# A change to a kernel

A Trainium2 kernel in raw Bass. Each change is traced through the code before it is run; then its result is given, and at the end why.

## The inputs

From the reference program:

~~~python
D_MODEL = 1024
BATCH = 1
SEQ = 1024
DEPTH = 1
CHUNK = 64
D_MIX = D_MODEL
M_HEADS = 4
M_WIDTH = D_MIX // 2
M_HEAD_DIM = M_WIDTH // M_HEADS
CONV_K = 4
A_HEAD_DIM = 64
A_WIDTH = D_MIX - M_WIDTH
A_HEADS = A_WIDTH // A_HEAD_DIM
A_KV_HEADS = 2
A_GROUPS = A_HEADS // A_KV_HEADS
WINDOW = 128
W_CHUNKS = WINDOW // CHUNK
REL_BUCKETS = 32
REL_MAX_DIST = 128
N_GROUPS = 4
EXPERTS_PER_GROUP = 4
N_EXPERTS = N_GROUPS * EXPERTS_PER_GROUP
TOP_K_INNER = 2
D_EXPERT = 512
RMS_EPS = 1e-6
PROJ_SIZES = (M_WIDTH, M_WIDTH, M_WIDTH, M_WIDTH, M_HEADS, M_HEADS,
              A_WIDTH, A_KV_HEADS * A_HEAD_DIM, A_KV_HEADS * A_HEAD_DIM)
PROJ_WIDTH = sum(PROJ_SIZES)
F_GATE_OFFSET = 4 * M_WIDTH + M_HEADS
kernel_name = "hymba_mlstm_swa_sink_hier_moe"
_drawn_inputs = setup_inputs
def setup_inputs(seed: int = 0) -> dict:
    key = jax.random.key(seed)
    ks = jax.random.split(key, 20)
    f32 = jnp.float32
    nrm = lambda k, shape, sc: jax.random.normal(k, shape, f32) * sc
    b_in = nrm(ks[2], (DEPTH, PROJ_WIDTH), 0.02)
    b_in = b_in.at[:, F_GATE_OFFSET:F_GATE_OFFSET + M_HEADS].add(jnp.linspace(3.0, 6.0, M_HEADS))
    return {
        "x": nrm(ks[0], (BATCH, SEQ, D_MODEL), 1.0),
        "norm_mix": 1.0 + nrm(ks[1], (DEPTH, D_MODEL), 0.02),
        "w_in": nrm(ks[3], (DEPTH, D_MODEL, PROJ_WIDTH), D_MODEL ** -0.5),
        "b_in": b_in,
        "conv_qk": nrm(ks[4], (DEPTH, CONV_K, 2 * M_WIDTH), CONV_K ** -0.5),
        "mlstm_norm": 1.0 + nrm(ks[5], (DEPTH, M_WIDTH), 0.02),
        "sinks": nrm(ks[6], (DEPTH, A_HEADS), 0.5),
        "rel_bias": nrm(ks[7], (REL_BUCKETS, A_HEADS), 0.5),
        "w_out": nrm(ks[8], (DEPTH, D_MIX, D_MODEL), D_MIX ** -0.5),
        "norm_ffn": 1.0 + nrm(ks[9], (DEPTH, D_MODEL), 0.02),
        "w_grp": nrm(ks[10], (DEPTH, D_MODEL, N_GROUPS), D_MODEL ** -0.5),
        "b_grp": nrm(ks[11], (DEPTH, N_GROUPS), 0.01),
        "w_er": nrm(ks[12], (DEPTH, D_MODEL, N_EXPERTS), D_MODEL ** -0.5),
        "b_er": nrm(ks[13], (DEPTH, N_EXPERTS), 0.01),
        "w_gate": nrm(ks[14], (DEPTH, N_EXPERTS, D_MODEL, D_EXPERT), D_MODEL ** -0.5),
        "w_up": nrm(ks[15], (DEPTH, N_EXPERTS, D_MODEL, D_EXPERT), D_MODEL ** -0.5),
        "w_down": nrm(ks[16], (DEPTH, N_EXPERTS, D_EXPERT, D_MODEL), D_EXPERT ** -0.5),
        "norm_final": 1.0 + nrm(ks[17], (D_MODEL,), 0.02),
    }
def setup_inputs(seed=0):
    import zlib
    import numpy as np
    out = dict(_drawn_inputs(seed))
    spreads = {}
    factors = {'mlstm_norm': 3.302,
     'sinks': 8.0,
     'b_grp': 15.47,
     'b_er': 20.486,
     'norm_final': 8.258,
     'norm_ffn': 3.346}
    for name, (base, spread) in spreads.items():
        noise = np.random.default_rng([zlib.crc32(name.encode()), seed]).standard_normal(out[name].shape)
        drawn = base * np.exp(spread * noise) if base else spread * noise
        out[name] = __import__('jax').numpy.asarray(drawn.astype(out[name].dtype))
    for name, factor in factors.items():
        out[name] = (out[name] * factor).astype(out[name].dtype)
    return out
~~~

## The kernel

This version passes the check below. Parts that the changes do not touch are left out, as marked.

~~~python
from contextlib import ExitStack
import numpy as np
import concourse.bass as bass
from concourse import mybir
P = 128
S = 1024
D = 1024
NT = S // P
KD = D // P
H = 4
QC = 64
NQ = S // QC
A_PAIRS = 4
NE = 16
# ... lines 15 to 17 left out
MAXU = 23
NU = 28
COLS = 128
# ... lines 21 to 28 left out
CONST = {}
# ... lines 30 to 33 left out
    CONST[_n] = (_at, _at + _w)
# ... lines 35 to 49 left out
    put("iota", np.tile(r, (P, 1)))
# ... lines 51 to 64 left out
def build(nc, x, norm_mix, w_in, b_in, conv_qk, mlstm_norm, sinks, rel_bias, w_out, norm_ffn,
          w_grp, b_grp, w_er, b_er, w_gate, w_up, w_down, norm_final, consts, out):
    fp32, f32r, i32 = mybir.dt.float32, mybir.dt.float32r, mybir.dt.int32
    ALU, ACT, AX = mybir.AluOpType, mybir.ActivationFunctionType, mybir.AxisListType
# ... lines 69 to 77 left out
    with ctx:
# ... lines 79 to 87 left out
        def at(name, offset, shape, dt=fp32):
            return nc.alloc_sbuf_tensor_at(name, shape, dt, offset=SLAB0 + offset)
# ... lines 90 to 95 left out
        ones = small("ones", [P, P])
# ... lines 97 to 111 left out
        fin = small("fin", [P, 4 * NT])
        tab = small("tab", [P, 3 * NU + 1], i32)
        idxcs = [small(f"idxc{i}", [P, 2], i32) for i in range(2)]
        idsc = small("idsc", [P, 2], i32)
# ... lines 116 to 122 stand in the diff
        GATE = H * VW
        vm_at = region(4 * NT * (GATE + 512))
        VM = at("VM", vm_at, [P, NT, GATE + 512])
        V1 = VM[:, :, 0:GATE].rearrange("p t (h w) -> p t h w", w=VW)
# ... lines 127 to 139 left out
        rowI, rowF, rowB, rowM, rowA, rowX, rowR = (
            at(n, qk_at + 4 * KB * i, [H, S])
            for i, n in enumerate(("rowI", "rowF", "rowB", "rowM", "rowA", "rowX", "rowR")))
# ... lines 143 to 154 left out
        arg, ptm, qs, kw, t1, sq, ibc = (
            at(n, akv_at + 2 * KB * i, [P, H, P])
            for i, n in enumerate(("arg", "ptm", "qs", "kw", "t1", "sq", "ibc")))
# ... lines 158 to 211 left out
        def tbuf(name, shape, dt=fp32):
            n = 4
            for s in shape[1:]:
                n *= s
            o = t_at[0]
            t_at[0] += -(-n // 32) * 32
            return at(name, o, shape, dt)
        v8 = tbuf("v8", [P, NT, 8])
        gmax = tbuf("gmax", [P, NT])
        ohs = tbuf("ohs", [P, 2, NT, NE])
        oh1, oh2 = ohs[:, 0, :, :], ohs[:, 1, :, :]
        mk = tbuf("mk", [P, NT, NE])
        cum = tbuf("cum", [P, NT + 1, NE])
        posr = tbuf("posr", [P, NT, 2])
        hii = tbuf("hii", [P, NT, 2], i32)
        lowf = tbuf("lowf", [P, NT, 2])
        colf = tbuf("colf", [P, NT, 2])
        tie = tbuf("tie", [P, 4])
        pen = tbuf("pen", [P, 4])
        tie16 = tbuf("tie16", [P, NE])
        elm = tbuf("elm", [P, NE])
        best = tbuf("best", [P, 3])
        prod = tbuf("prod", [P, 2, EARLY, NE])
        assert t_at[0] <= hn_at + 32 * KB
        t_at[0] = hn_at + 24 * KB
        comb = tbuf("comb", [P, NT, NE])
        part = tbuf("part", [P, NT, NE])
        dgl = tbuf("dgl", [P, NT, 4])
        gm = tbuf("gm", [P, 6, NT])
        who = tbuf("who", [P, COLS // 2, 2])
        padf = tbuf("padf", [P, COLS // 2, 2])
        ecol = tbuf("ecol", [P, COLS], i32)
# ... lines 244 to 253 stand in the diff
        fjunk = at("fjunk", qk_at + 48 * KB, [P, D])
        last_tile = at("last_tile", qk_at + 52 * KB, [P, D])
        rows_ = XGS[0]
        def tile_of(i):
            return VM[:, i, 0:D] if i < NT - 1 else last_tile[:, :]
# ... lines 259 to 265 left out
        PS = ctx.enter_context(nc.psum_tensor("PS", [P, 8, 512], fp32))
        def C(name, rows=P):
            lo, hi = CONST[name]
            return cst[0:rows, lo:hi]
        ident = C("ident")
# ... lines 271 to 278 left out
        s_mln = semaphore("s_mln")
# ... lines 280 to 285 left out
        s_nfin = semaphore("s_nfin")
# ... lines 287 to 291 left out
        s_sca = semaphore("s_sca")
# ... lines 293 to 329 left out
        s_tanh = semaphore("s_tanh")
# ... lines 331 to 370 left out
        s_tab = semaphore("s_tab")
        s_idx = semaphore("s_idx")
        s_ids = semaphore("s_ids")
        s_cnt = semaphore("s_cnt")
        s_uni = semaphore("s_uni")
# ... lines 376 to 381 left out
        s_idxc = semaphore("s_idxc")
        s_gath = (semaphore("s_gath"), s_mln)
        s_xt = semaphore("s_xt")
        s_xh = semaphore("s_xh")
        s_xl = semaphore("s_xl")
# ... lines 387 to 398 left out
        s_f4 = semaphore("s_f4")
# ... lines 400 to 458 left out
        def group_lo(dve, g):
            for h in range(2):
                dve.wait_ge(s_phi, 2 * g + h + 1)
                nc.vector.tensor_tensor(WP[:, g % 2, 4 * h:4 * h + 4, 1, :], wraw[:, h, :, :],
                                        WP[:, g % 2, 4 * h:4 * h + 4, 0, :].bitcast(fp32),
                                        ALU.subtract).then_inc(s_plo, 1)
# ... lines 465 to 490 left out
        def _(sp):
# ... lines 492 to 496 left out
            for g in range(NG):
# ... lines 498 to 510 left out
                if g == 1:
                    sp.wait_ge(s_rb, 1)
                    sp.dma_start(bias_rows, rbrow[:, :].unsqueeze(1).to_broadcast([8, QC, 192])).then_inc(s_bias, 16)
# ... lines 514 to 563 left out
            def load_piece(j, e):
                w, k0 = pieces[j]
                nk, width = (4, F) if j < 4 else (2, D)
                src = w[0, bass.ds(e, 1), :, :].rearrange("e (k p) n -> p (e k) n", p=P)[:, k0:k0 + nk, :]
# ... lines 568 to 578 left out
            store_acc(sp, NT - 2)
            store_acc(sp, NT - 1)
            sp.wait_ge(s_tab, 1)
            n_loop = sp.value_load(tab[0:1, 3 * NU:3 * NU + 1], min_val=NE - 2, max_val=MAXU - 1)
# ... lines 583 to 599 stand in the diff
            sp.wait_ge(s_wused, 6 * n_loop + 4 + SPLITS)
            sp.wait_ge(s_xt, 4 * n_loop + 8)
            sp.wait_ge(s_sca, 32 * n_loop + 64)
            for i in range(NT):
                sp.dma_start(tile_of(i), acc_dram[i * P:(i + 1) * P, :]).then_inc(s_vm[i], 16)
            for i in range(NT):
                sp.wait_ge(s_f4, i + 1)
# ... lines 607 to 612 stand in the diff
            pool.wait_ge(s_pw, 1)
            for i in range(NT):
                pool.wait_ge(s_ssq, i + 1)
                nc.gpsimd.tensor_scalar(stat[:, 8 + i:9 + i], stat[:, i:i + 1], 1.0 / D, EPS,
# ... lines 617 to 620 left out
            with nc.allow_non_contiguous_dma(reason="8 sinks"):
                for j in range(2):
                    for h2 in range(2):
                        src = bass.AP(sinks.tensor, sinks.offset + 2 * j + h2, [[0, QC], [4, 2]])
# ... lines 625 to 645 left out
            for h in range(2):
                pool.dma_start(acc_dram[S + P * h:S + P * h + P, :].rearrange("p (a n) -> p a n", n=P),
                               ones[:, :].unsqueeze(1).to_broadcast([P, D // P, P])).then_inc(s_sca, 16)
            pool.wait_ge(s_idx, 1)
            def settle(col):
                nc.gpsimd.tensor_tensor(stat[:, col:col + 1], stat[:, 32:33], stat[:, 32:33], ALU.add)
            def gather_half(hf, rows, par):
                nc.gpsimd.indirect_dma_start(
                    XGS[par][:, hf, :], None, xn_dram, bass.IndirectOffsetOnAxis(ap=rows[:, hf:hf + 1], axis=0)
                ).then_inc(s_gath[par], 16)
            def scatter_half(hf):
# ... lines 657 to 666 stand in the diff
            def gather_gates(rows):
                for hf in range(2):
                    nc.gpsimd.indirect_dma_start(
                        gt[:, hf:hf + 1], None, comb_dram, bass.IndirectOffsetOnAxis(ap=rows[:, hf:hf + 1], axis=0)
                    ).then_inc(s_gate, 16)
            gather_half(0, idx, 0)
            gather_half(1, idx, 0)
# ... lines 674 to 683 stand in the diff
            n_loop = pool.value_load(tab[0:1, 3 * NU:3 * NU + 1], min_val=NE - 2, max_val=MAXU - 1)
            def unit(u, par, more=1):
                here, following = column(u), column(u + 1)
# ... lines 687 to 693 stand in the diff
                        pool.dma_start(XGS[par][0:1, 1, :], xn_dram[0:1, :]).then_inc(s_gath[par], 16)
                pool.wait_ge(s_hb, 2 * u + 2)
                nc.gpsimd.tensor_copy(gixc[:, :], gix[:, bass.ds(following, 2)]).then_inc(s_idxc, 1)
                pool.wait_ge(s_idxc, 3 * u + 2 + more)
                settle(46)
                gather_gates(gixc)
                pool.wait_ge(s_sca, 32 * u + 32)
# ... lines 701 to 707 stand in the diff
                    scatter_half(1)
                with pool.If(filled < 1):
                    pool.dma_start(acc_dram[S + P:S + P + 1, :], YB[0:1, 1, :]).then_inc(s_sca, 16)
                if more:
                    pool.wait_ge(s_gath[par], 16 * u + 64)
                    settle(42)
                pool.wait_ge(s_ye, 2 * u + 4)
                settle(45)
                scatter_half(0)
            with pool.Fori(0, MAXU - 1, 2) as u:
                with pool.If(u < n_loop):
                    unit(u, 0)
                    unit(u + 1, 1)
            unit(n_loop, 0, more=0)
            at_last = column(n_loop + 1)
            pool.wait_ge(s_sca, 32 * n_loop + 64)
            settle(47)
            nc.gpsimd.tensor_copy(idsc[:, :], ids[:, bass.ds(at_last, 2)]).then_inc(s_idxc, 1)
            nc.gpsimd.tensor_copy(idxcs[0][:, :], idx[:, bass.ds(at_last, 2)]).then_inc(s_idxc, 1)
            pool.wait_ge(s_xt, 4 * n_loop + 4)
            settle(48)
            pool.wait_ge(s_idxc, 3 * n_loop + 5)
            settle(49)
            for hf in range(2):
                nc.gpsimd.indirect_dma_start(
                    rows_[:, hf, :], None, acc_dram, bass.IndirectOffsetOnAxis(ap=idxcs[0][:, hf:hf + 1], axis=0)
                ).then_inc(s_gath[0], 16)
# ... lines 735 to 737 left out
            pool.wait_ge(s_out0, 16 * NT // 2)
            pool.wait_ge(s_out1, 16 * NT // 2)
            for n, hf in enumerate((1, 0)):
                pool.wait_ge(s_f4, NT + n + 1)
# ... lines 742 to 749 stand in the diff
            act.dma_start(nmb[:, :], bcast(norm_mix, D)).then_inc(s_nmb, 16)
            for i in range(NT):
                act.wait_ge(s_xin[i], 16)
                if i >= 1:
# ... lines 754 to 767 left out
            A(rowX[:, :], rowX[:, :], ACT.Exp, scale=-1.0).then_inc(s_lf2, 1)
# ... lines 769 to 789 left out
            A(colE[:, :, :], colE[:, :, :], ACT.Exp, scale=-1.0).then_inc(s_cole, 1)
# ... lines 791 to 794 left out
            for j in range(33):
# ... lines 796 to 809 left out
                if j % 2 == 0:
# ... lines 811 to 818 left out
                    if 1 <= c <= 8:
                        act.wait_ge(s_conv, c)
                        dst_ = (kT if c <= 4 else qT)[:, (c - 1) % 4, :]
                        A(tb[:, :], dst_, ACT.Tanh, scale=0.5).then_inc(s_tanh, 1)
# ... lines 823 to 834 left out
                if j >= 25:
# ... lines 836 to 840 left out
                    A(tb[:, 0:512].rearrange("p (a b) -> p a b", a=2), vo[:, i, :, :], ACT.Tanh,
                      scale=0.5).then_inc(s_tanh, 1)
# ... lines 843 to 861 left out
            def hi_piece(u, d):
                later, j = TURN[d] if d else (0, 0)
                act.wait_ge(s_raw[j], 16 * (u + later) + 16)
                act.wait_ge(s_wused, 6 * u + d + 1)
                A(WH[:, d % SPLITS, :], RAW[:, j, :], ACT.Copy).then_inc(s_whi, 1)
# ... lines 867 to 897 left out
            def unit(u, par):
# ... lines 899 to 901 left out
                for hf in (1, 0):
                    A(SG[:, hf, :], PS[:, 2 * hf, :], ACT.Tanh, scale=0.5).then_inc(s_th, 1)
# ... lines 904 to 911 left out
                act.wait_ge(s_sca, 32 * u + 32)
                act.wait_ge(s_dn1, u + 1)
                for half in range(2):
                    last = A(YB[:, 1, 512 * half:512 * half + 512], PS[:, 1 + 2 * half, :], ACT.Copy, scale=0.5)
                last.then_inc(s_ye, 1)
                hi_piece(u, 8)
                act.wait_ge(s_wused, 6 * u + 7 + SPLITS)
                A(YB[:, 0, :], PS[:, 4:6, :].rearrange("p a b -> p (a b)"), ACT.Copy, scale=0.5).then_inc(s_ye, 1)
                hi_piece(u, 9)
            nc.scalar.sem_inc(s_ye, 2)
            hi_piece(0, 1)
# ... lines 923 to 925 left out
            hi_piece(0, 2)
# ... lines 927 to 931 left out
            hi_piece(0, 3)
            act.wait_ge(s_tab, 1)
            n_loop = act.value_load(tab[0:1, 3 * NU:3 * NU + 1], min_val=NE - 2, max_val=MAXU - 1)
            with act.Fori(0, MAXU - 1, 2) as u:
                with act.If(u < n_loop):
                    unit(u, 0)
                    unit(u + 1, 1)
            unit(n_loop, 0)
            u = n_loop + 1
            act.wait_ge(s_wused, 6 * u + 3 + SPLITS)
            for hf in (1, 0):
                A(SG[:, hf, :], PS[:, 2 * hf, :], ACT.Tanh, scale=0.5).then_inc(s_th, 1)
            def square(c, tile):
                if c >= 1:
# ... lines 946 to 954 stand in the diff
                square(i, tile_of(i))
            for n, hf in enumerate((1, 0)):
                act.wait_ge(s_fz, NT + n + 1)
                square(NT + n, rows_[:, hf, :])
        @block.vector
        def _(dve):
            V = nc.vector
            linked = [0]
            def link(ins):
                linked[0] += 1
                ins.then_inc(s_dve, 1)
                dve.wait_ge(s_dve, linked[0])
            def four(bank):
                return PS[:, bank, :].rearrange("p (a b) -> p a b", a=4)
            V.memset(ones[:, :], 1.0).then_inc(s_set, 1)
# ... lines 970 to 975 left out
            def evac_x(i):
                for n in (2 * i, 2 * i + 1):
                    dve.wait_ge(s_xhi, n + 1)
                    k = 4 * (n % 2)
                    V.tensor_tensor(HNL[:, k:k + 4, P * i:P * i + P], four(n % 4),
                                    HNH[:, k:k + 4, P * i:P * i + P].bitcast(fp32), ALU.subtract).then_inc(s_evd, 1)
            for i in range(NT):
# ... lines 983 to 989 left out
                if i == 6:
                    dve.wait_ge(s_wgh, 1)
                    V.tensor_tensor(gate_cols(1), wg8_if, gate_cols(0).bitcast(fp32),
                                    ALU.subtract).then_inc(s_wgl, 1)
# ... lines 994 to 1037 left out
            V.tensor_tensor(colW[:, :, :], colA[:, :, :], rbc[:, :, 2 * NT:3 * NT].rearrange("p h c -> p c h"),
                            ALU.subtract).then_inc(s_col, 1)
# ... lines 1040 to 1048 left out
            def output_lo(h):
                dve.wait_ge(s_woh, h + 1)
                V.tensor_tensor(WOL[:, 2 * h:2 * h + 2, :], wout[:, 4 + 2 * h:6 + 2 * h, :],
                                WOH[h][:, :, :].bitcast(fp32), ALU.subtract).then_inc(s_wol, 1)
            def attention_lo(c):
                dve.wait_ge(s_aqh, c + 1)
                V.tensor_tensor(AQL[:, :, c, :], aqT[:, :, c, :],
                                AQH[:, c % 2, :, :].rearrange("p (k j) w -> p k (j w)", k=2).bitcast(fp32),
                                ALU.subtract).then_inc(s_aql, 1)
            for j in range(33):
# ... lines 1059 to 1074 left out
                if j % 2 == 0:
                    if c < NQ:
# ... lines 1077 to 1087 left out
                        V.tensor_tensor(smx[:, 3, :], smx[:, 1, :], nsink[:, :], ALU.subtract).then_inc(s_att1, 1)
# ... lines 1089 to 1172 left out
            def onehots(ms):
                for m in ms:
                    c, r = m // 2, m % 2
                    V.tensor_scalar(low[:, m, :], C("iota"), lowf[:, c, r:r + 1], None, ALU.is_equal)
                    V.tensor_scalar(high[:, (m + 4) % (2 * NT), :], C("iota"), colf[:, c, r:r + 1],
                                    C("tokid")[:, c:c + 1], ALU.is_equal, ALU.mult).then_inc(s_oh, 1)
# ... lines 1179 to 1263 left out
            dve.wait_ge(s_cnt, 1)
            link(V.tensor_tensor(count, PS[0:NE, 2, 0:1], C("back", NE), ALU.add))
            link(V.tensor_scalar(acu[:, 0:4], C("sizes", NE), count, None, ALU.is_lt))
            V.tensor_reduce(units, acu[:, 0:4], AX.X, ALU.add).then_inc(s_uni, 1)
            dve.wait_ge(s_ix, 1)
            V.tensor_scalar(idx[:, 0:COLS], PS[:, 1, 0:COLS], -1.0, 0.0, ALU.add, ALU.max).then_inc(s_idx, 1)
            link(V.tensor_copy(who[:, :, :], PS[:, 1, 0:COLS].rearrange("p (u h) -> p u h", h=2)))
            def lo_piece(u, d):
                dve.wait_ge(s_whi, 6 * u + d + 1)
                V.tensor_tensor(WLS[d % SPLITS][:, :], RAW[:, TURN[d][1] if d else 0, :],
                                WH[:, d % SPLITS, :].bitcast(fp32), ALU.subtract).then_inc(s_wlo, 1)
            V.tensor_tensor(dgl[:, :, :], lg[:, :, 0:4], gmax[:, :].unsqueeze(2).to_broadcast([P, NT, 4]), ALU.subtract)
            V.tensor_tensor(gm[:, 0, :], v8[:, :, 1], v8[:, :, 0], ALU.subtract).then_inc(s_d1, 1)
            dve.wait_ge(s_cnt, 2)
            link(V.tensor_copy(first, PS[0:NE, 2, 1:2]))
            link(V.tensor_tensor(last_, first, units, ALU.add))
            link(V.scalar_tensor_tensor(ends, first, float(UNIT), count, ALU.mult, ALU.add))
            V.tensor_scalar(acu[:, 0:NU], C("u", NE), last_, None, ALU.is_ge)
            V.tensor_scalar(acu[:, 2 * NU:3 * NU], C("u", NE), last_, units, ALU.is_ge, ALU.mult)
            link(V.tensor_scalar(acu[:, NU:2 * NU], C("u", NE), first, None, ALU.is_ge))
            V.scalar_tensor_tensor(acu[:, NU:2 * NU], C("u128", NE), ends, acu[:, NU:2 * NU], ALU.is_lt, ALU.mult)
            V.tensor_copy(acu[:, 3 * NU:], units).then_inc(s_uni, 1)
            dve.wait_ge(s_d2, 2)
            link(V.tensor_reduce(gm[:, 2, :], dgl[:, :, :], AX.X, ALU.add))
# ... lines 1288 to 1290 left out
            V.tensor_tensor(comb[:, :, :], oh1[:, :, :], gm[:, 4, :].unsqueeze(2).to_broadcast([P, NT, NE]), ALU.mult)
            link(V.tensor_tensor(part[:, :, :], oh2[:, :, :], gm[:, 5, :].unsqueeze(2).to_broadcast([P, NT, NE]),
                                 ALU.mult))
            V.tensor_tensor(comb[:, :, :], comb[:, :, :], part[:, :, :], ALU.add).then_inc(s_cmb, 1)
            dve.wait_ge(s_cnt, 3)
            counts = PS[:, 2, 8:8 + 3 * NU + 1]
            link(V.tensor_scalar(tab[:, 0:NU], counts[:, 0:NU], float(NE - 1), None, ALU.min))
            V.tensor_copy(tab[:, NU:2 * NU], counts[:, NU:2 * NU])
# ... lines 1299 to 1349 stand in the diff
                                            ALU.is_equal, ALU.mult))
                V.scalar_tensor_tensor(ids[:, 0:COLS].rearrange("p (u h) -> p u h", h=2), who[:, :, :], -1.0,
                                       padf[:, :, :], ALU.add, ALU.add)
                link(V.tensor_scalar(ecol[:, :], C("iota"), 1.0 / 8, 1.0 / 16 - 0.5, ALU.mult, ALU.add))
                V.memset(idx[:, COLS:], 0)
                V.memset(gix[:, COLS:], 0)
                V.tensor_scalar(ids[:, COLS:], C("spare"), -1.0, None, ALU.add)
                V.scalar_tensor_tensor(gix[:, 0:COLS], idx[:, 0:COLS], float(NE), ecol[:, :],
                                       ALU.mult, ALU.add).then_inc(s_ids, 1)
            dve.wait_ge(s_tab, 1)
            n_loop = dve.value_load(tab[0:1, 3 * NU:3 * NU + 1], min_val=NE - 2, max_val=MAXU - 1)
            def last_lo_piece(u, d):
                dve.wait_ge(s_whi, 6 * u + d)
                V.tensor_tensor(WLS[d % SPLITS][:, :], RAW[:, TURN[d][1], :],
                                WH[:, d % SPLITS, :].bitcast(fp32), ALU.subtract).then_inc(s_wlo, 1)
            def x_lo(u, g, par):
                dve.wait_ge(s_xh, 4 * u + g + 1)
                V.tensor_tensor(XL[:, par, 2 * g:2 * g + 2, :], PS[:, 6 + g % 2, :].rearrange("p (a b) -> p a b", a=2),
                                XH[:, par, 2 * g:2 * g + 2, :].bitcast(fp32), ALU.subtract).then_inc(s_xl, 1)
            def hidden_lo(u, n, hf):
                dve.wait_ge(s_hhi, 2 * u + n + 1)
                V.tensor_tensor(HL[:, :, P * hf:P * hf + P], PS[:, 7 - hf, :].rearrange("p (a b) -> p a b", a=4),
                                HH[:, :, P * hf:P * hf + P].bitcast(fp32), ALU.subtract).then_inc(s_hlo, 1)
            def unit(u, par):
                x_lo(u + 1, 0, 1 - par)
                lo_piece(u, 4)
                for n, hf in enumerate((1, 0)):
# ... lines 1377 to 1379 left out
                x_lo(u + 1, 1, 1 - par)
# ... lines 1381 to 1385 left out
                x_lo(u + 1, 2, 1 - par)
# ... lines 1387 to 1389 left out
                x_lo(u + 1, 3, 1 - par)
                lo_piece(u, 5)
                hidden_lo(u, 0, 1)
                hidden_lo(u, 1, 0)
                for d in (6, 7, 8, 9):
# ... lines 1395 to 1409 stand in the diff
                    unit(u, 0)
                    unit(u + 1, 1)
            unit(n_loop, 0)
            u = n_loop + 1
            for n, hf in enumerate((1, 0)):
# ... lines 1415 to 1427 stand in the diff
            def variance(c):
                dve.wait_ge(s_f2a, c + 1)
                V.tensor_scalar(var_of(c), sum_of(c), 1.0 / D, EPS, ALU.mult, ALU.add).then_inc(s_fv, 1)
# ... lines 1431 to 1444 stand in the diff
                else:
                    dve.wait_ge(s_wused, 6 * u + 6 + SPLITS)
# ... lines 1447 to 1452 stand in the diff
        @block.tensor
        def _(pe):
            mm, tr = nc.tensor.matmul, nc.tensor.transpose
            pe.wait_ge(s_cst, 16)
            def split3(bank, ah, al, bh, bl, start, stop):
                mm(bank, ah, bh, start=start, stop=False)
                mm(bank, ah, bl, start=False, stop=False)
                return mm(bank, al, bh, start=False, stop=stop)
            def both(bank, i, w):
                for k in range(KD):
                    mm(bank, HNH[:, k, P * i:P * i + P], w[:, k, :, :], start=(k == 0), stop=False)
                    last = mm(bank, HNL[:, k, P * i:P * i + P], w[:, k, :, :], start=False, stop=(k == KD - 1))
                return last
            def job(n):
# ... lines 1467 to 1470 left out
                if kind == "x":
                    if b == 0:
                        pe.wait_ge(s_xs, a + 1)
                    for k in range(4):
                        last = tr(bank[:, P * k:P * k + P], xs[:, a % 2, P * (4 * b + k):P * (4 * b + k) + P], ident)
# ... lines 1476 to 1505 left out
            tr(PS[:, 4, 0:45], rows45[:, :], C("ident", 45)[:, 0:45]).then_inc(s_cols_ps, 1)
            pe.wait_ge(s_relt, 16)
            mm(PS[0:8, 5, 0:192], relt[:, :], C("onehot", 32), start=True, stop=True).then_inc(s_rb_ps, 1)
# ... lines 1509 to 1631 left out
            for s in range(NT + 3):
# ... lines 1633 to 1648 left out
                if s == NT + 1:
                    nc.tensor.sem_inc(s_wused, SPLITS)
# ... lines 1651 to 1663 left out
                if s < NT:
# ... lines 1665 to 1669 left out
                    for h in range(H):
                        mm(head_ps(1, h), ptm[:, h, :], V1[:, s, h, :], start=True, stop=False)
                        last = mm(head_ps(1, h), qs[:, h, :], Cst[:, h, :], start=False, stop=True)
                    last.then_inc(s_num, 1)
                    if s < NT - 1:
                        pe.wait_ge(s_kw, s + 1)
                        for h in range(H):
                            last = mm(head_ps(2, h), kw[:, h, :], V1[:, s, h, :], start=True, stop=True)
# ... lines 1678 to 1680 left out
                if s >= 3:
# ... lines 1682 to 1684 left out
                    for k in range(KD):
                        if c == NT - 1 and k == 4:
                            pe.wait_ge(s_rte, 2 * c + 2)
                        last = mm(PS[:, logits_bank(c), 0:20], xnT[:, k, :], wr[:, k, :],
# ... lines 1689 to 1694 left out
            rank(EARLY, NT - EARLY, 3)
            mm(PS[0:NE, 2, 0:1], cum[:, NT, :], ones[:, 0:1], start=True, stop=True).then_inc(s_cnt, 1)
            tables(range(2 * EARLY, 2 * NT)).then_inc(s_ix, 1)
            pe.wait_ge(s_uni, 1)
# ... lines 1699 to 1709 stand in the diff
                        last = tr(PS[:, 6 + g % 2, UNIT * k + P * hf:UNIT * k + P * hf + P],
                                  XGS[par][:, hf, P * (2 * g + k):P * (2 * g + k) + P], ident)
                last.then_inc(s_xt, 1)
            def gate_up(par, j, slot, hf, chunks=range(4)):
# ... lines 1714 to 1727 left out
            def hidden_transposes(u, n, hf):
                pe.wait_ge(s_hb, 2 * u + n + 1)
                pe.wait_ge(s_xl, 4 * u + n + 7)
                for f in range(4):
                    last = tr(PS[:, 7 - hf, P * f:P * f + P], HB[:, hf, P * f:P * f + P], ident)
                last.then_inc(s_htt, 1)
            def last_hidden(u, n, hf):
                pe.wait_ge(s_hb, 2 * u + n + 1)
# ... lines 1736 to 1742 stand in the diff
                pe.wait_ge(s_ye, 2 * u + 1)
                for j in (1, 2):
                    if j == 2:
                        pe.wait_ge(s_xl, 4 * u + 4)
                    pe.wait_ge(s_wlo, 6 * u + j + 1)
                    with pe.If(second > 0):
                        gate_up(par, j, j, 1)
                    gate_up(par, j, j, 0).then_inc(s_wused, 1)
                    if j == 1:
                        pe.wait_ge(s_gath[1 - par], 16 * u + 48)
                    x_group(j - 1, 1 - par)
                pe.wait_ge(s_wlo, 6 * u + 4)
                with pe.If(second > 0):
                    gate_up(par, 3, 0, 1)
                pe.wait_ge(s_xl, 4 * u + 5)
                x_group(2, 1 - par)
                gate_up(par, 3, 0, 0).then_inc(s_wused, 1)
                pe.wait_ge(s_xl, 4 * u + 6)
# ... lines 1761 to 1763 left out
                with pe.If(next_second > 0):
# ... lines 1765 to 1771 left out
                with pe.If(second > 0):
# ... lines 1773 to 1777 left out
                down(4, 2, 0, 1).then_inc(s_wused, 1)
                pe.wait_ge(s_wlo, 6 * u + 7)
                with pe.If(second > 0):
                    down(5, 0, 1, 0)
# ... lines 1782 to 1789 stand in the diff
            pe.wait_ge(s_tab, 1)
# ... lines 1791 to 1805 stand in the diff
                    unit(u + 1, 1)
            unit(n_loop, 0)
            u, par = n_loop + 1, 1
            second = has_second(u)
            pe.wait_ge(s_ye, 2 * u + 1)
            pe.wait_ge(s_xl, 4 * u + 4)
            for j, slot in ((1, 1), (2, 2), (3, 0)):
                pe.wait_ge(s_wlo, 6 * u + j + 1)
                with pe.If(second > 0):
# ... lines 1815 to 1820 left out
            with pe.If(second > 0):
# ... lines 1822 to 1828 left out
            with pe.If(second > 0):
# ... lines 1830 to 1848 left out
~~~

## The check

Each version is built for the chip and then run in the instruction-level simulator with its race detector on. The run must end, and the outputs must be finite and agree with the reference within bounds. A version can fail by a data race, a semaphore race, a deadlock, NaN or inf, wrong values, a read of memory that it has not written, or a refusal by the build. The simulator fills memory that was never written with NaN and refuses most reads of bytes that still belong to an earlier tile.

## Change 1, to the kernel above

~~~diff
--- before.py
+++ after.py
@@ -116,7 +116,6 @@
         gixc = small("gixc", [P, 2], i32)
         gt = small("gt", [P, 2])
         cst_at = 0
-        tab2 = at("tab2", cst_at + 4 * (CONST["sel"][0] + 3 * (COLS + 8)), [P, 3 * NU + 1], i32)
         idx, ids, gix = (at(n, cst_at + 4 * (CONST["sel"][0] + (COLS + 8) * i), [P, COLS + 2], i32)
                          for i, n in enumerate(("idx", "ids", "gix")))
         VW = P + 1
@@ -244,10 +243,7 @@
         cs = tbuf("cs", [NE, 6])
         acu = tbuf("acu", [NE, 3 * NU + 1])
         kk_ = tbuf("kk_", [P, NU])
-        um = tbuf("um", [NU, 16])
-        uv = tbuf("uv", [NU, 3])
-        uw = tbuf("uw", [NU, NU])
-        ur = tbuf("ur", [NU, 3, NU])
+        idle_ = tbuf("idle_", [P, NU])
         assert t_at[0] <= hn_at + 28 * KB
         low = at("low", akv_at, [P, 2 * NT, P], f32r)
         high = at("high", akv_at + 8 * KB, [P, 2 * NT, P], f32r)
@@ -583,17 +579,16 @@
             sp.wait_ge(s_wlo, 1)
             load_piece(0, sp.value_load(tab[0:1, 1:2], min_val=0, max_val=NE - 1))
             sp.wait_ge(s_cmb, 1)
-            sp.wait_ge(s_tab, 2)
             sp.dma_start(comb_dram.rearrange("(t p e) o -> p t (e o)", p=P, e=NE), comb[:, :, :]).then_inc(s_cmbst, 16)
             with sp.Fori(0, MAXU - 1) as u:
                 with sp.If(u < n_loop):
-                    e1 = sp.value_load(tab2[0:1, bass.ds(u + 1, 1)], min_val=0, max_val=NE - 1)
-                    e2 = sp.value_load(tab2[0:1, bass.ds(u + 2, 1)], min_val=0, max_val=NE - 1)
+                    e1 = sp.value_load(tab[0:1, bass.ds(u + 1, 1)], min_val=0, max_val=NE - 1)
+                    e2 = sp.value_load(tab[0:1, bass.ds(u + 2, 1)], min_val=0, max_val=NE - 1)
                     for d in range(1, 7):
                         later, j = TURN[d]
                         sp.wait_ge(s_wlo, 6 * u + d + 1)
                         load_piece(j, e2 if later else e1)
-            e1 = sp.value_load(tab2[0:1, bass.ds(n_loop + 1, 1)], min_val=0, max_val=NE - 1)
+            e1 = sp.value_load(tab[0:1, bass.ds(n_loop + 1, 1)], min_val=0, max_val=NE - 1)
             for d in (1, 2, 3, 5, 6):
                 sp.wait_ge(s_wlo, 6 * n_loop + d + 1)
                 load_piece(TURN[d][1], e1)
@@ -607,6 +602,8 @@
                 sp.dma_start(out2d[i * P:(i + 1) * P, :], tile_of(i)).then_inc((s_out0, s_out1)[i % 2], 16)
             sp.wait_ge(s_out0, 16 * NT // 2)
             sp.wait_ge(s_out1, 16 * NT // 2)
+            sp.wait_ge(s_sca, 32 * n_loop + 96)
+            nc.sync.sem_inc(s_f4, 1)
         @block.gpsimd
         def _(pool):
             nc.gpsimd.memset(stat[:, 32:40], -0.5).then_inc(s_pw, 1)
@@ -657,10 +654,10 @@
                 nc.gpsimd.indirect_dma_start(
                     acc_dram, bass.IndirectOffsetOnAxis(ap=idsc[:, hf:hf + 1], axis=0), YB[:, hf, :], None,
                     compute_op=ALU.add).then_inc(s_sca, 16)
-            def column(u, tab=tab2):
+            def column(u):
                 return pool.value_load(tab[0:1, bass.ds(u + 2 * NU, 1)], min_val=0, max_val=COLS)
-            def gather(u, n, par, tab=tab2):
-                nc.gpsimd.tensor_copy(idxcs[par][:, :], idx[:, bass.ds(column(u, tab), 2)]).then_inc(s_idxc, 1)
+            def gather(u, n, par):
+                nc.gpsimd.tensor_copy(idxcs[par][:, :], idx[:, bass.ds(column(u), 2)]).then_inc(s_idxc, 1)
                 pool.wait_ge(s_idxc, n)
                 settle(41)
                 gather_half(0, idxcs[par], par)
@@ -674,10 +671,9 @@
             pool.wait_ge(s_acc, 16 * NT)
             pool.wait_ge(s_xn, NT + 1)
             pool.wait_ge(s_tab, 1)
-            gather(1, 1, 1, tab)
+            gather(1, 1, 1)
             gather_half(1, idxcs[1], 1)
             pool.wait_ge(s_ids, 1)
-            pool.wait_ge(s_tab, 2)
             pool.wait_ge(s_cmbst, 16)
             gather_gates(gix)
             pool.dma_start(nfin, bcast(norm_final, D)).then_inc(s_nfin, 16)
@@ -687,7 +683,7 @@
                 if more:
                     pool.wait_ge(s_xt, 4 * u + 4)
                     gather(u + 2, 3 * u + 2, par)
-                    second = pool.value_load(tab2[0:1, bass.ds(u + 2 + NU, 1)], min_val=0, max_val=1)
+                    second = pool.value_load(tab[0:1, bass.ds(u + 2 + NU, 1)], min_val=0, max_val=1)
                     with pool.If(second > 0):
                         gather_half(1, idxcs[par], par)
                     with pool.If(second < 1):
@@ -701,7 +697,7 @@
                 nc.gpsimd.tensor_copy(idsc[:, :], ids[:, bass.ds(here, 2)]).then_inc(s_idxc, 1)
                 pool.wait_ge(s_idxc, 3 * u + 3 + more)
                 settle(43)
-                filled = pool.value_load(tab2[0:1, bass.ds(u + NU, 1)], min_val=0, max_val=1)
+                filled = pool.value_load(tab[0:1, bass.ds(u + NU, 1)], min_val=0, max_val=1)
                 pool.wait_ge(s_ye, 2 * u + 3)
                 settle(44)
                 with pool.If(filled > 0):
@@ -742,8 +738,6 @@
                 nc.gpsimd.indirect_dma_start(
                     out2d, bass.IndirectOffsetOnAxis(ap=idsc[:, hf:hf + 1], axis=0), rows_[:, hf, :], None,
                     bounds_check=S - 1, oob_is_err=False).then_inc(s_sca, 16)
-            pool.wait_ge(s_sca, 32 * n_loop + 96)
-            settle(50)
         @block.scalar
         def _(act):
             A = nc.scalar.activation
@@ -946,9 +940,9 @@
                     act.wait_ge(s_f2a, c)
                 A(fjunk[:, :], tile, ACT.Square, accum_out=sum_of(c)).then_inc(s_f2a, 1)
             hi_piece(u, 5)
-            hi_piece(u, 6)
             for i in range(NT):
                 if i == 2:
+                    hi_piece(u, 6)
                     hidden_hi(u, 0, 1)
                     hidden_hi(u, 1, 0)
                 act.wait_ge(s_vm[i], 32)
@@ -1299,51 +1293,12 @@
             half_ = hii[:, 0, 0:1]
             link(V.tensor_scalar(half_, counts[:, 3 * NU:], 0.5, -0.75, ALU.mult, ALU.add))
             V.tensor_scalar(tab[:, 3 * NU:], half_, 2.0, None, ALU.mult)
+            V.tensor_scalar(idle_[:, :], C("u"), counts[:, 3 * NU:], float(COLS), ALU.is_ge, ALU.mult)
             link(V.scalar_tensor_tensor(kk_[:, :], counts[:, 2 * NU:3 * NU], -1.0, C("u"), ALU.mult, ALU.add))
             link(V.scalar_tensor_tensor(kk_[:, :], tab[:, 0:NU], 4.0, kk_[:, :], ALU.mult, ALU.add))
-            V.tensor_scalar(tab[:, 2 * NU:3 * NU], kk_[:, :], 2.0, float(COLS - 2), ALU.mult, ALU.min).then_inc(s_tab, 1)
-            q, rank_, a_, b_, key, fixed, pos_ = (um[:, i:i + w] for i, w in
-                                                  ((0, 4), (4, 1), (5, 1), (6, 1), (7, 1), (8, 1), (9, 1)))
-            expert_, second_, column_ = (uv[:, i:i + 1] for i in range(3))
-            number = C("tokid", NU)[:, 0:1]
-            def order_values():
-                dve.wait_ge(s_cnt, 4)
-                link(V.tensor_copy(q, PS[0:NU, 4, 0:4]))
-                V.tensor_copy(second_, q[:, 1:2]).then_inc(s_uni, 1)
-                link(V.tensor_scalar(expert_, q[:, 0:1], float(NE - 1), None, ALU.min))
-                link(V.scalar_tensor_tensor(column_, q[:, 2:3], -1.0, number, ALU.mult, ALU.add))
-                link(V.scalar_tensor_tensor(column_, expert_, 4.0, column_, ALU.mult, ALU.add))
-                link(V.tensor_scalar(pos_, number, q[:, 3:4], 1000.0, ALU.is_gt, ALU.mult))
-                link(V.tensor_tensor(column_, column_, pos_, ALU.add))
-                link(V.tensor_scalar(column_, column_, float(COLS // 2 + 1), -1.0, ALU.min, ALU.add))
-                link(V.tensor_scalar(fixed, number, -2.5, 0.0, ALU.add, ALU.min))
-                V.scalar_tensor_tensor(fixed, fixed, 100.0, pos_, ALU.mult, ALU.add)
-            def order_keys():
-                dve.wait_ge(s_cnt, 5)
-                dve.wait_ge(s_uni, 3)
-                link(V.tensor_copy(rank_, PS[0:NU, 4, 4:5]))
-                V.scalar_tensor_tensor(a_, rank_, -1.0, number, ALU.mult, ALU.add)
-                link(V.scalar_tensor_tensor(b_, rank_, 2.0, number, ALU.mult, ALU.subtract))
-                link(V.scalar_tensor_tensor(b_, b_, 1.5, second_, ALU.add, ALU.mult))
-                link(V.tensor_tensor(key, a_, b_, ALU.add))
-                link(V.tensor_tensor(key, key, fixed, ALU.add))
-                V.tensor_scalar(uw[:, :], C("ident", NU)[:, 0:NU], key, None, ALU.mult).then_inc(s_uni, 1)
-            def order_places():
-                dve.wait_ge(s_cnt, 6)
-                link(V.tensor_scalar(ur[:, 0, :], PS[0:NU, 4, 8:8 + NU], key, None, ALU.is_lt))
-                link(V.tensor_reduce(pos_, ur[:, 0, :], AX.X, ALU.add))
-                link(V.tensor_scalar(uw[:, :], C("iota", NU)[:, 0:NU], pos_, None, ALU.is_equal))
-                V.tensor_tensor(ur[:, :, :], uw[:, :].unsqueeze(1).to_broadcast([NU, 3, NU]),
-                                uv[:, :].unsqueeze(2).to_broadcast([NU, 3, NU]), ALU.mult).then_inc(s_uni, 1)
-            def ordered_table():
-                dve.wait_ge(s_cnt, 7)
-                V.tensor_copy(tab2[:, 0:2 * NU], PS[:, 5, 0:2 * NU])
-                V.tensor_copy(tab2[:, 3 * NU:], tab[:, 3 * NU:])
-                V.tensor_scalar(tab2[:, 2 * NU:3 * NU], PS[:, 5, 2 * NU:3 * NU], 2.0, None,
-                                ALU.mult).then_inc(s_tab, 1)
-            order_values()
+            link(V.tensor_tensor(kk_[:, :], kk_[:, :], idle_[:, :], ALU.add))
+            V.tensor_scalar(tab[:, 2 * NU:3 * NU], kk_[:, :], 2.0, float(COLS), ALU.mult, ALU.min).then_inc(s_tab, 1)
             lo_piece(0, 0)
-            order_keys()
             def scatter_rows():
                 link(V.scalar_tensor_tensor(padf[:, :, :], who[:, :, :], 0.0,
                                             C("spare").unsqueeze(1).to_broadcast([P, COLS // 2, 2]),
@@ -1395,15 +1350,13 @@
                     lo_piece(u, d)
             x_lo(0, 0, 0)
             x_lo(0, 1, 0)
-            order_places()
             lo_piece(0, 1)
-            x_lo(0, 2, 0)
-            x_lo(0, 3, 0)
-            ordered_table()
             scatter_rows()
             dve.wait_ge(s_ids, 1)
             dve.wait_ge(s_cmbst, 16)
             lo_piece(0, 2)
+            x_lo(0, 2, 0)
+            x_lo(0, 3, 0)
             lo_piece(0, 3)
             with dve.Fori(0, MAXU - 1, 2) as u:
                 with dve.If(u < n_loop):
@@ -1415,13 +1368,13 @@
                 dve.wait_ge(s_th, 2 * u + n + 1)
                 V.scalar_tensor_tensor(HB[:, hf, :], SG[:, hf, :], 1.0, PS[:, 2 * hf, :],
                                        ALU.add, ALU.mult).then_inc(s_sil, 1)
+            last_lo_piece(u, 5)
             dve.wait_ge(s_sil, 2 * u + 2)
             dve.wait_ge(s_gate, 32 * u + 32)
             dve.wait_ge(s_wused, 6 * u + 4 + SPLITS)
             for hf, bank in ((1, 3), (0, 1)):
                 V.scalar_tensor_tensor(HB[:, hf, :], HB[:, hf, :], gt[:, hf:hf + 1], PS[:, bank, :],
                                        ALU.mult, ALU.mult).then_inc(s_hb, 1)
-            last_lo_piece(u, 5)
             hidden_lo(u, 0, 1)
             hidden_lo(u, 1, 0)
             last_lo_piece(u, 6)
@@ -1431,14 +1384,7 @@
             def scale(c, tile):
                 dve.wait_ge(s_f3, c + 1)
                 V.scalar_tensor_tensor(tile, tile, rstd_of(c), nfin, ALU.mult, ALU.mult).then_inc(s_f4, 1)
-            dve.wait_ge(s_nfin, 16)
-            variance(0)
-            for c in range(NT):
-                if c + 1 < NT:
-                    variance(c + 1)
-                scale(c, tile_of(c))
-            dve.wait_ge(s_gath[0], 16 * n_loop + 64)
-            for n, hf in enumerate((1, 0)):
+            def last_rows(n, hf):
                 if hf:
                     dve.wait_ge(s_dn1, u + 1)
                     y = PS[:, 1:4:2, :]
@@ -1447,6 +1393,16 @@
                     y = PS[:, 4:6, :]
                 row = rows_[:, hf, :].rearrange("p (a b) -> p a b", a=2)
                 V.scalar_tensor_tensor(row, y, 0.5, row, ALU.mult, ALU.add).then_inc(s_fz, 1)
+            dve.wait_ge(s_nfin, 16)
+            variance(0)
+            for c in range(NT):
+                if c == 6:
+                    dve.wait_ge(s_gath[0], 16 * n_loop + 64)
+                    last_rows(0, 1)
+                    last_rows(1, 0)
+                if c + 1 < NT:
+                    variance(c + 1)
+                scale(c, tile_of(c))
             for n, hf in enumerate((1, 0)):
                 variance(NT + n)
                 scale(NT + n, rows_[:, hf, :])
@@ -1699,11 +1655,6 @@
             mm(PS[0:NE, 2, 1:2], C("tri", NE)[:, 0:NE], cs[:, 1:2], start=True, stop=True).then_inc(s_cnt, 1)
             pe.wait_ge(s_uni, 2)
             mm(PS[:, 2, 8:8 + 3 * NU + 1], ones[0:NE, :], acu[:, :], start=True, stop=True).then_inc(s_cnt, 1)
-            for i in range(3):
-                mm(PS[0:NU, 4, i:i + 1], acu[:, NU * i:NU * i + NU], ones[0:NE, 0:1], start=True, stop=True)
-            mm(PS[0:NU, 4, 3:4], ones[0:NE, 0:NU], acu[:, 3 * NU:], start=True, stop=True).then_inc(s_cnt, 1)
-            pe.wait_ge(s_uni, 3)
-            mm(PS[0:NU, 4, 4:5], C("tri", NU)[:, 0:NU], uv[:, 1:2], start=True, stop=True).then_inc(s_cnt, 1)
             def x_group(g, par):
                 for k in range(2):
                     for hf in range(2):
@@ -1736,7 +1687,7 @@
                 for f in range(4):
                     last = tr(PS[:, 7 - hf, P * f:P * f + P], HB[:, hf, P * f:P * f + P], ident)
                 last.then_inc(s_htt, 1)
-            def has_second(u, tab=tab2):
+            def has_second(u):
                 return pe.value_load(tab[0:1, bass.ds(u + NU, 1)], min_val=0, max_val=1)
             def unit(u, par):
                 second, next_second = has_second(u), has_second(u + 1)
@@ -1782,8 +1733,6 @@
                     down(5, 0, 1, 1)
                 down(5, 0, 0, 0).then_inc(s_dn1, 1)
                 down(5, 0, 0, 1).then_inc(s_wused, 1)
-            pe.wait_ge(s_uni, 4)
-            mm(PS[0:NU, 4, 8:8 + NU], ones[0:NU, 0:NU], uw[:, :], start=True, stop=True).then_inc(s_cnt, 1)
             pe.wait_ge(s_gath[0], 32)
             x_group(0, 0)
             x_group(1, 0)
@@ -1791,15 +1740,11 @@
             n_loop = pe.value_load(tab[0:1, 3 * NU:3 * NU + 1], min_val=NE - 2, max_val=MAXU - 1)
             pe.wait_ge(s_xl, 2)
             pe.wait_ge(s_wlo, 1)
-            with pe.If(has_second(0, tab) > 0):
+            with pe.If(has_second(0) > 0):
                 gate_up(0, 0, 0, 1)
             gate_up(0, 0, 0, 0).then_inc(s_wused, 1)
-            pe.wait_ge(s_uni, 5)
-            mm(PS[:, 5, 0:3 * NU], ones[0:NU, :], ur[:, :, :].rearrange("p a b -> p (a b)"),
-               start=True, stop=True).then_inc(s_cnt, 1)
             x_group(2, 0)
             x_group(3, 0)
-            pe.wait_ge(s_tab, 2)
             with pe.Fori(0, MAXU - 1, 2) as u:
                 with pe.If(u < n_loop):
                     unit(u, 0)
~~~

### Trace

1. The hunks in order.
- `tab2` is removed from the `cst` area.
- `um/uv/uw/ur` are replaced by `idle_ [P, NU]`.
- SP drops `s_tab >= 2`, reads `tab` instead of `tab2`, and ends with a wait on `s_sca` and a `sem_inc(s_f4, 1)`.
- Pool: `column`, `gather`, `second` and `filled` read `tab`. `s_tab >= 2` is gone, and so are the final `s_sca` wait and `settle(50)`.
- ACT: `hi_piece(u, 6)` in the tail moves behind squares 0 and 1.
- DVE: the column table caps at `COLS` with `idle_` added. The `order_*` helpers are removed (`s_cnt` 4 to 7, `s_uni` 3 to 5, `s_tab` 2).
- DVE start-up: `x_lo(0, 2, 0)` and `x_lo(0, 3, 0)` move behind `scatter_rows()` and `lo_piece(0, 2)`.
- DVE tail: `last_lo_piece(u, 5)` moves earlier, and `last_rows` runs at `c == 6`.
- PE: the ordering matmuls on banks 4 and 5 are removed, with `s_uni` waits 3, 4, 5 and `s_tab >= 2`. `has_second` reads `tab`.

2. Are table indices in range? An idle u has `C("u") >= total`, so `idle_` is 128, and `min(2*(kk+128), 128)` should give 128. `kk` is `4*expert - first-sum + u`, which is not strongly negative when expert is capped at 15. `idx`, `ids` and `gix` are 130 wide, so `bass.ds(128, 2)` covers 128 and 129. `scatter_rows` fills those before `s_ids`, and Pool waits `s_ids` before `unit`. The earlier `gather(1, 1, 1)` uses unit 1, a real unit since `n_loop` is at least 14. Closed.

3. Is `idle_` written before it is read? It is issued before two linked instructions, and DVE waits on their `s_dve` increments before the `tensor_tensor` that reads `idle_`. The Trainium skill's VectorE page says a semaphore or one intervening DVE op removes the stale read; both are here. Space: `um`+`uv`+`uw`+`ur` took 64+32+128+352 bytes rounded, while `idle_` takes 128. Closed.

4. Removed counters: the remaining `s_cnt` increments are 1, 2, 3, and DVE waits 1, 2, 3. `s_uni` increments are 1, 2, and PE waits 1, 2. `s_tab` reaches 1 and every printed remaining wait on it asks for 1. No printed waiter is stranded.

5. What did PE's removed `s_tab >= 2` order besides the table? The old DVE order was `x_lo(0, 2, 0)`, `x_lo(0, 3, 0)`, `ordered_table()`, the last incrementing `s_tab` to 2. PE entered the loop only after that, so both `x_lo` reads of PSUM were complete. `x_lo(u, g, par)` reads `PS[:, 6 + g % 2, :]`, so groups 2 and 3 read banks 6 and 7.

6. PE by hand in the new version:
- `x_group(0, 0)` writes bank 6 and `x_group(1, 0)` bank 7.
- `pe.wait_ge(s_xl, 2)`: groups 0 and 1 have been read.
- `gate_up(0, 0, 0, 0)`, then `x_group(2, 0)` into bank 6 and `x_group(3, 0)` into bank 7.
- Loop, u = 0, `unit(0, 0)`: `pe.wait_ge(s_ye, 1)`. ACT's `nc.scalar.sem_inc(s_ye, 2)` stands before `hi_piece(0, 1)`.
- j = 1: `pe.wait_ge(s_wlo, 2)`, `gate_up(par, 1, 1, 0)`, `pe.wait_ge(s_gath[1], 48)`, `x_group(0, 1)`.
`x_group(0, 1)` transposes into `PS[:, 6 + 0, ...]`, bank 6, the bank holding group 2 of unit 0. `x_group` has no wait inside.

7. Does a wait cover DVE's read of group 2? That read is `x_lo(0, 2, 0)`, which brings `s_xl` to 3. The wait `pe.wait_ge(s_xl, 4 * u + 4)` is under `if j == 2`, after the j = 1 `x_group`. `s_wlo >= 2` is met by `lo_piece(0, 1)`. New DVE order: `lo_piece(0, 1)` (s_wlo 2), `scatter_rows()`, wait `s_ids`, wait `s_cmbst >= 16`, `lo_piece(0, 2)` (3), only then `x_lo(0, 2, 0)`. So `s_wlo >= 2` says nothing of it.

8. Does `s_gath[1] >= 48` cover it? It is `s_mln`, with a base from earlier, plus Pool's two halves of unit 1. Pool issues those after `s_acc`, `s_xn` and `s_tab >= 1`, ahead of `pool.wait_ge(s_ids, 1)`. Those waits do not follow from `s_xl` 3. `gate_up` is partly left out, but its signature `(par, j, slot, hf, chunks)` carries no unit number, so a growing `s_xl` count cannot be formed there. The suspicion stays open and leads to a failure.

9. Do middle trips share it? At u = 7, bank 6 was last used by hidden transposes, which wait `s_xl >= 4u + n + 7`. The following unit starts behind the down products that need `hidden_lo`, so group 2 was already read. Only the first trip relied on `s_tab`. There, the delay on DVE includes `s_cmbst`, a DMA completion, so PE is likely to arrive first and overwrite group 2 before `x_lo(0, 2, 0)` subtracts. PE's write and DVE's read of bank 6 are unordered, and the Trainium skill's PSUM page makes a simultaneous TensorE write and VectorE read of one bank and quadrant a collision.

10. Bank 7: `x_group(1, 1)` follows the j = 2 wait for `s_xl >= 4`, so it is safe.

11. ACT and DVE tail. With u = n_loop+1, `hi_piece(u, 5)` waits `s_wused` 6u+6 (piece 2 used), and `last_lo_piece(u, 5)` waits `s_whi` 6u+5, which it raises. Squares 0 and 1 need `s_vm[0]` and `s_vm[1]`, loaded by SP on counts of unit n_loop (`s_xt` 4n+8, `s_sca` 32n+64). `hi_piece(u, 6)` then follows. No cycle. Whether `fjunk` overlays something PE still reads depends on omitted placements.

12. `last_rows` at c = 6 needs `s_gath[0]`, `s_dn1` and `s_wused`. These come from Pool's gather and from PE's down products, which depend on `hidden_hi` at i = 2 and `hidden_lo`, both earlier. `s_fz` still rises before squares 8 and 9. Closed.

13. SP's `sem_inc(s_f4, 1)` comes after `s_sca >= 32n+96`, which needs both output scatters, which Pool issues after `s_f4 >= 10`. The extra increment cannot satisfy an earlier wait. Closed.

14. Weighing: tables, counters and tail close. The start-up reorder together with the removed `s_tab >= 2` leaves PE's `x_group(0, 1)` write of bank 6 unordered against DVE's `x_lo(0, 2, 0)` read. The missing order holds on every schedule and is met in the first loop trip, before any output could be compared. The forecast is a data race on PSUM bank 6.

Verdict before the run: it fails with a data race (chance of passing: 6 in 100).

### Result

The version failed with a data race.

~~~text
PsumBankConflict: PSUM bank conflict (core 0): Activation READ(PS) and the earlier PE WRITE(PS) both use PSUM bank 6, partitions 0-31, and nothing orders them: the earlier instruction is PE instruction #2517 and engine Activation is only synchronized with PE instructions through #2497.
Prior Instruction I-6917 :  PE Matmult out=[dt.float32@PS_set+3456:[[4096, 128], [1, 128]]] in=[dt.float32@cst_49_set:[[1319, 128], [1, 128]], dt.float32@XG1_137_set+1152:[[2048, 128], [1, 128]]] start_tensor_calc=True stop_tensor_calc=True is_transpose=True tile_size=(128, 128) tile_position=(0, 0)  update:S[s_xt]++1
Current Instruction I-1826 : ACT Activation wait:S[s_xt]>=3 out=[dt.float32r@XH_140_set+1024:[[4096, 128], [1, 512]]] in=[dt.float32@PS_set+3072:[[4096, 128], [1, 512]], 0, 1, 0] func=ActivationFunctionType.Copy  update:S[s_xh]++1
~~~

## Trying a fix

Steps 7 and 9 found it: I-6917 is `x_group(0, 1)` in bank 6. The caught reader is Activation splitting unit 0's group 2 (`s_xt` 3), not DVE. A repair can supply `s_xl >= 4 * u + 3`, covering both readers; placed after `gate_up`, it keeps the new order.

~~~diff
--- before.py
+++ after.py
@@ -1702,4 +1702,5 @@
                     if j == 1:
                         pe.wait_ge(s_gath[1 - par], 16 * u + 48)
+                        pe.wait_ge(s_xl, 4 * u + 3)
                     x_group(j - 1, 1 - par)
                 pe.wait_ge(s_wlo, 6 * u + 4)
~~~

`x_lo(0, 2, 0)` waits for Activation's `s_xh` 3 before raising `s_xl` to 3, so PE now starts behind both reads. Its prerequisites on DVE need only transposes and first products already issued, so no cycle appears. On later trips the count is already reached. Groups 1 and 2 keep their waits for 4 and 5. The remaining risk is an overlay in the start-up or tail whose placement is left out; it looks smaller than the evidence for this cure. Chance of passing: 85 in 100.

The patched version passed the check.

The run confirms that the missing `s_xl` count was the whole fault for the simulator; the patched version was not run on a chip. The patch cures it. On the first trip `x_group(0, 1)` gives up its start ahead of the two reads. The forecast's "need only transposes and first products" is false: `dve.wait_ge(s_cmbst, 16)`, a DMA's completion, also stands ahead of `x_lo(0, 2, 0)`.

## Why change 1 failed

The rule is the check's own: accesses of two engines to one PSUM bank and the same partitions must be ordered. Before the change `pe.wait_ge(s_tab, 2)` did it, since `ordered_table()` followed both late `x_lo` calls. The Trainium skill's PSUM page says simultaneous ones collide on hardware, and a late reader would get unit 1's data, so a chip could be harmed too (not run).

The trace in hindsight. The forecast was right. Steps 5 to 8 decided it: the removed `s_tab` >= 2 had carried the order, and `s_wlo` >= 2 does not replace it. One detail in step 13 is false: Pool issues the first output scatter after `s_f4` >= 9 and only the second after `s_f4` >= 10. `s_sca` >= 32n+96 needs both, so that step's conclusion stands. The trace named DVE's `x_lo(0, 2, 0)` as the reader; the message names ACT's copy of the same group, which `x_lo` itself waits for, so one missing wait leaves both open. The result settles step 8's doubt about left-out waits in `gate_up`: none ordered the pair. Step 9's middle trip and step 11's `fjunk` question rest on left-out lines; the patched version's pass showed no fault at either, in the simulator only. The runs showed no second fault.

To carry over. When a wait is removed, or accesses are moved behind the increment that it counts, list every PSUM access that the wait also ordered, by all engines. Then check that each later access by another engine to the same bank and partitions, the first trip's included, is still ordered behind them.
